# A change to a kernel

A Trainium2 kernel in raw Bass. Each change is traced through the code before it is run; then its result is given, and at the end why.

## The inputs

From the reference program:

~~~python
D_MODEL = 1024
BATCH = 1
SEQ = 1024
DEPTH = 1
DEC_BATCH = 8
DEC_SEQ = 8
PAST_LEN = 1024
PAGE_SIZE = 128
M_HEADS = 4
M_DQK = 128
M_DV = D_MODEL // M_HEADS
M_CHUNK = 64
A_HEADS = 16
A_KV = 4
A_HD = D_MODEL // A_HEADS
A_GROUP = A_HEADS // A_KV
WINDOW = 128
WIN_CACHE = min(WINDOW, PAST_LEN)
D_FF = 4 * D_MODEL
EPS = 1e-6
F_BIAS = 3.0
_SIZES = (M_HEADS * M_DQK, M_HEADS * M_DQK, M_HEADS * M_DV, M_HEADS * M_DV, M_HEADS, M_HEADS,
          A_HEADS * A_HD, A_KV * A_HD, A_KV * A_HD, D_MODEL, D_MODEL)
D_IN = 2 * M_HEADS * M_DQK + 2 * M_HEADS * M_DV + 2 * M_HEADS + A_HEADS * A_HD + 2 * A_KV * A_HD + 2 * D_MODEL
kernel_name = 'hybrid_mlstm_swa_sink_decoder_step'
_drawn_inputs = setup_inputs
def setup_inputs(seed: int = 0) -> dict:
    key = jax.random.key(seed)
    ks = jax.random.split(key, 20)
    nrm = lambda k, shape, scale: jax.random.normal(k, shape, jnp.float32) * scale
    b_i = nrm(ks[9], (DEPTH, M_HEADS), 0.1)
    b_f = F_BIAS + nrm(ks[10], (DEPTH, M_HEADS), 0.5)
    return {
        'x_prompt': nrm(ks[0], (BATCH, SEQ, D_MODEL), 1.0),
        'x_sample': nrm(ks[1], (DEC_BATCH, DEC_SEQ, D_MODEL), 1.0),
        'state_C': nrm(ks[2], (DEPTH, DEC_BATCH, M_HEADS, M_DQK, M_DV), 0.3),
        'state_n': nrm(ks[3], (DEPTH, DEC_BATCH, M_HEADS, M_DQK), 1.0),
        'state_m': jax.random.uniform(ks[4], (DEPTH, DEC_BATCH, M_HEADS), jnp.float32, -1.0, 1.0),
        'cache_k': nrm(ks[5], (DEPTH, DEC_BATCH, WIN_CACHE, A_KV, A_HD), 1.0),
        'cache_v': nrm(ks[6], (DEPTH, DEC_BATCH, WIN_CACHE, A_KV, A_HD), 1.0),
        'norm_attn': 1.0 + nrm(ks[7], (DEPTH, D_MODEL), 0.02),
        'w_in': nrm(ks[8], (DEPTH, D_MODEL, D_IN), D_MODEL ** -0.5),
        'b_gate': jnp.concatenate([b_i, b_f], axis=-1),
        'mlstm_norm': 1.0 + nrm(ks[11], (DEPTH, M_HEADS * M_DV), 0.02),
        'sinks': nrm(ks[12], (DEPTH, A_HEADS), 0.5),
        'w_out': nrm(ks[13], (DEPTH, D_MODEL, D_MODEL), D_MODEL ** -0.5),
        'norm_mlp': 1.0 + nrm(ks[14], (DEPTH, D_MODEL), 0.02),
        'w_up': nrm(ks[15], (DEPTH, D_MODEL, D_FF), D_MODEL ** -0.5),
        'w_down': nrm(ks[16], (DEPTH, D_FF, D_MODEL), D_FF ** -0.5),
        'norm_final': 1.0 + nrm(ks[17], (D_MODEL,), 0.02),
    }
def setup_inputs(seed=0):
    import zlib
    import numpy as np
    out = dict(_drawn_inputs(seed))
    spreads = {}
    factors = {'mlstm_norm': 21.572, 'sinks': 200.0, 'norm_mlp': 9.047, 'norm_final': 23.528}
    for name, (base, spread) in spreads.items():
        noise = np.random.default_rng([zlib.crc32(name.encode()), seed]).standard_normal(out[name].shape)
        drawn = base * np.exp(spread * noise) if base else spread * noise
        out[name] = __import__('jax').numpy.asarray(drawn.astype(out[name].dtype))
    for name, factor in factors.items():
        out[name] = (out[name] * factor).astype(out[name].dtype)
    return out
~~~

## The kernel

This version passes the check below. Parts that the changes do not touch are left out, as marked.

~~~python
from contextlib import ExitStack
import concourse.bass as bass
from concourse import mybir
F32 = mybir.dt.float32
F32R = mybir.dt.float32r
I32 = mybir.dt.int32
ALU = mybir.AluOpType
ACT = mybir.ActivationFunctionType
P = 128
D = 1024
SEQ = 1024
NSEQ = 8
DSEQ = 8
T = SEQ + NSEQ * DSEQ
NT = (T + P - 1) // P
KT = D // P
# ... lines 17 to 25 left out
EPS = 1e-6
# ... lines 27 to 33 left out
C_AK = C_AQ + D
C_AV = C_AK + NKV * HD
C_GA = C_AV + NKV * HD
C_GB = C_GA + D
# ... lines 38 to 40 left out
QK_SCALE = float(DK) ** -0.5
ATT_SCALE = float(HD) ** -0.5
NG = FF // WCOLS
def rows_of(i):
    return P if i < NT - 1 else T - P * (NT - 1)
# ... lines 46 to 52 left out
    return out
BLOCKS = block_list()
NPROJ = len(BLOCKS) - 4
NATURAL = ("v", "av", "out")
def n_units(b):
    return NT if BLOCKS[b][0] in NATURAL else 2 * len(CHUNKS)
def side_by_side(b, u):
    return b > 0 and BLOCKS[b][0] in ("v", "av") and u == NT - 1
V_ADDS = [b for b in range(NPROJ) if side_by_side(b, NT - 1)]
FIRST_UNIT = [sum(n_units(x) for x in range(b)) for b in range(NPROJ + 1)]
PROJ_UNITS = FIRST_UNIT[NPROJ]
OUT_UNITS = 4 * NT
B_MLP = len(BLOCKS)
RING = 3
SPLIT_AT = 3
WARM = 14
NB = SEQ // P
# ... lines 70 to 75 stand in the diff
UP_ORDER = [(0, 1), (0, 2), (1, 1), (1, 2), (0, 0), (1, 0)]
HT = SEQ // 2
HB = HT // P
HD2 = D // 2
LAST = NG - 1
A11, A12, A22, A21, S1, S2, S3, S4 = 0, 1, 2, 3, 3, 4, 5, 6
B11, B12, B21, B22, T1, T2, T3, T4 = range(8)
PLACE = ["P5 0", "P5 1", "P5 2", "P5 3", "P1 0", "N 0", "P1 1", "N 1", "P1 2", "P7 0", "P7 1", "P1 3", "P7 2", "P7 3",
         "P2 0", "P6 0", "P6 1", "P2 1", "P6 2", "P6 3", "P2 2", "P4 0", "P4 1", "P2 3", "P4 2", "P4 3",
         "P3 0", "P3 1", "P3 2", "P3 3"]
BY_POOL = [x for x in PLACE if x[:2] in ("P1", "P2")]
BY_DVE = [x for x in PLACE if x[:2] not in ("P1", "P2")]
DN_UNITS, DN_READS, DN_COPIES = len(PLACE), len(BY_DVE), len(BY_POOL)
BANKS = 8
LAST_BANKS = (4, 5, 6, 7, 2, 3)
def up_unit_of(g, u):
    return (FIRST_ORDER if isinstance(g, int) and g == 0 else UP_ORDER)[u]
def unit_bank(g, u):
    return (0, 1, 2, 3, 6, 7)[u] if isinstance(g, int) and g == 0 else (6, 7, 0, 1, 2, 3)[u]
def hid_parts(g, u):
# ... lines 96 to 101 left out
    else:
        if c0 < HT:
            out.append((A11 * HT + c0, c0, min(cn, HT - c0)))
        if isinstance(g, int) and g == LAST and c0 + cn > HT:
# ... lines 106 to 108 left out
def tile_of(t):
    return t % NT if t < 2 * NT else DN_ORDER[t % NT]
def units_of(first, last):
    return [(b, u) for b in range(first, last + 1) for u in range(n_units(b))]
def spread(units, slots):
    n, out, at = sum(slots), [], 0
    for k in range(len(slots)):
        upto = -(-len(units) * sum(slots[:k + 1]) // n)
        out.append(units[at:upto])
        at = upto
# ... lines 119 to 121 left out
SAMPLE_AT = ORDER.index(NT - 1)
# ... lines 123 to 127 left out
    out, at = [], 1
# ... lines 129 to 144 left out
def pairs_before(s):
    p, x = divmod(s, NT)
    return p * PAIRS + sum(len(pairs_in(y)) for y in range(x))
# ... lines 148 to 151 left out
ATT_UNITS = [sum(len(x) for x in y) for y in (FILL_P0, FILL_SS, FILL_P1)]
BANK_OF, BANK_BEFORE, _used = [], [], {}
for _n in range(PROJ_UNITS):
    _at = _n - ATT_FIRST
    in_prompt = 0 <= _at < ATT_UNITS[0] or ATT_UNITS[0] + ATT_UNITS[1] <= _at < sum(ATT_UNITS)
# ... lines 157 to 164 left out
def layer_kernel(nc, x_prompt, x_sample, state_C, state_n, state_m, cache_k, cache_v, norm_attn, w_in, b_gate,
# ... lines 166 to 180 left out
    with ctx:
# ... lines 182 to 186 left out
        def sem(name):
            return ctx.enter_context(nc.semaphore(name))
# ... lines 189 to 194 left out
        gain_b = sb("gain_b", [P, D])
# ... lines 196 to 201 left out
        stat = sb("stat", [P, 3, NT])
        rstd = sb("rstd", [P, 3, NT])
        neghalf = sb("neghalf", [P, 2])
# ... lines 205 to 207 left out
        with ExitStack() as s:
            a = scope_alloc(s)
            x2 = a("x2", [P, NT, D])
# ... lines 211 to 219 left out
            with ExitStack() as s2:
                a2 = scope_alloc(s2)
                ybuf = a2("ybuf", [P, 2, D])
                junk2 = a2("junk2", [P, D])
# ... lines 224 to 229 left out
        with ExitStack() as s:
            a = scope_alloc(s)
            xin = a("xin", [P, 3, D])
            xn = a("xn", [P, 2, D])
            junk = a("junk", [P, D])
# ... lines 235 to 307 left out
        gain_in = sem("gain_in")
        const_in = sem("const_in")
        consts = sem("consts")
        norm_sq = sem("norm_sq")
        norm_rs = sem("norm_rs")
# ... lines 313 to 318 left out
        gemm_v = sem("gemm_v")
        free_v = sem("free_v")
# ... lines 321 to 396 left out
        hi_done = sem("hi_done")
        sq_done = sem("sq_done")
        lo_done = sem("lo_done")
        up_lo = sem("up_lo")
        t_f = sem("t_f")
        t_h = sem("t_h")
        t_l = sem("t_l")
        s_f = sem("s_f")
        s_h = sem("s_h")
        s_l = sem("s_l")
        free_c = sem("free_c")
        c_added = sem("c_added")
        joined = sem("joined")
        halves = sem("halves")
        lowered = sem("lowered")
        y_out = [sem(f"y_out{n}") for n in range(2)]
# ... lines 413 to 418 stand in the diff
            return t[:, b % 2, k * n:(k + 1) * n]
        def w_stat(t, b, k, tile):
            return w_view(t, b, k)[:, tile * P:(tile + 1) * P]
        def part_cols(b, half):
            n = BLK if b == 0 else KT * WCOLS
            return slice(0, n) if half is None else slice(half * (n // 2), (half + 1) * (n // 2))
        def mq(p, hh, at):
            return hT[:, p * GRP + hh, at]
        def mk(p, hh, at):
            return hT[:, p * GRP + 2 + hh, at]
        def half_view(n, rows):
            return bank[n][:, :].rearrange("p (k t) -> p k t", t=P)[:, :, 0:rows]
        RAW_DMAS = [{"aq": 4, "mo": 4, "ga": 4, "gb": 4, "out": 2}.get(x[0], 1) for x in BLOCKS]
        RAW_DMAS[0] = 1
        RAW_AT = [16 * sum(RAW_DMAS[b % 2:b + 1:2]) for b in range(B_MLP)]
        RAW_ALL = RAW_AT[-2:]
        def by_group(v):
            return v.rearrange("t (g c) -> t g c", g=GRP)
        def cols(i):
            return slice(i * P, i * P + rows_of(i))
# ... lines 439 to 455 left out
        def made(g, name):
            return g * DN_UNITS + (OUT_UNITS + PLACE.index(name) + 1)
        def read(g, n):
            return g * DN_READS + (OUT_UNITS + n)
# ... lines 460 to 465 left out
        def _(sp):
            def load_block(b):
# ... lines 468 to 478 left out
                elif kind in ("v", "mk", "mq", "av", "ak"):
# ... lines 480 to 482 left out
                elif kind == "out":
# ... lines 484 to 504 left out
            sp.dma_start(gain_b[:, :], norm_attn[0].partition_broadcast(P)).then_inc(gain_in, 16)
# ... lines 506 to 562 left out
            def mlstm(p):
# ... lines 564 to 572 left out
                for x in range(S_PER):
# ... lines 574 to 580 left out
                    elif p:
# ... lines 582 to 605 left out
            def sampled(fills):
# ... lines 607 to 632 left out
                for s in range(NSEQ):
                    at = slice(s * DSEQ, (s + 1) * DSEQ)
# ... lines 635 to 650 left out
            sp.dma_start(gain_b[:, :], norm_mlp[0].partition_broadcast(P)).then_inc(gain_in, 16)
            load_block(NPROJ + 1)
            sp.wait_ge(mg_lo, NT)
            for i in range(NT):
                sp.dma_start(x2[0:rows_of(i), i, :], x_rows(i)).then_inc(x2_in[i], 16)
# ... lines 656 to 659 left out
                             w_up_k[:, :, bass.ds(g * WCOLS, WCOLS)]).then_inc(raw_in[0], 16)
            def dn_dma(g):
                sp.dma_start(raw[:, 1, 0:2 * D].rearrange("p (k c) -> p k c", k=2),
                             w_dn_k[:, bass.ds(2 * g, 2), :]).then_inc(raw_in[1], 16)
            sp.wait_ge(gemm_v, 3 * NT)
            up_dma(0)
            sp.wait_ge(gemm_v, OUT_UNITS)
            dn_dma(0)
            with sp.Fori(1, NG) as g:
                sp.wait_ge(gemm_a, g * UP_UNITS + PROJ_UNITS)
                up_dma(g)
                sp.wait_ge(gemm_v, g * DN_UNITS + OUT_UNITS)
                dn_dma(g)
            sp.wait_ge(c_added, LAST * DN_COPIES)
            sp.dma_start(gain_b[:, :], norm_final.partition_broadcast(P)).then_inc(gain_in, 16)
            sp.wait_ge(free_v, read(LAST, 2))
# ... lines 676 to 686 stand in the diff
            sp.wait_ge(cin_out[1], 2 * 16 * PAIRS)
            sp.wait_ge(out_dma, 16 * (2 * NSEQ + 2 + 2 + 2 * NSEQ))
            sp.wait_ge(y_out[0], 16 * ((NT + 1) // 2 + 1))
            sp.wait_ge(y_out[1], 16 * (NT // 2))
        @block.tensor
        def _(pe):
            def tr(out, in_, rows):
                return nc.tensor.transpose(out, in_, ident[0:rows, 0:rows])
            def norm_transposes(t, src):
                i = t % NT
                rows = rows_of(i)
                pe.wait_ge(norm_xn, t + 1)
                for h in range(2):
                    n = 2 * t + h
                    if n >= 4:
                        pe.wait_ge(norm_lo, n - 3)
# ... lines 703 to 821 left out
            def ml_pair(s, g):
# ... lines 823 to 831 left out
                for half in range(2):
                    rows = slice(32 * half, 32 * half + 32)
# ... lines 834 to 874 left out
            def at_scores(u):
# ... lines 876 to 878 left out
                for g in range(2):
                    for qb in range(2):
                        k0, k1 = (64 * qb if i else P), 192 + 64 * qb
                        for half in range(2):
                            at, q = slice(64 * half, 64 * half + 64), slice(64 * qb, 64 * qb + 64)
# ... lines 884 to 894 left out
            def at_values(pair):
# ... lines 896 to 898 left out
                elif pair:
                    pe.wait_ge(at_o, pair)
                u = 2 * pair + 1
                for kb in range(2):
                    if kb:
                        pe.wait_ge(at_p1, u + 1)
                    elif i:
# ... lines 906 to 921 left out
            def ss_scores(b):
# ... lines 923 to 926 left out
                for kv in range(NKV):
                    p, half = divmod(kv, 2)
                    at = slice(64 * half, 64 * half + 64)
# ... lines 930 to 940 left out
            def ss_values(b):
# ... lines 942 to 945 left out
                for x in range(2):
                    for kv in range(NKV):
                        rows, at = slice(32 * kv, 32 * kv + 32), slice(kv * HD, kv * HD + HD)
# ... lines 949 to 1030 left out
            for cq in range(4):
                b = NPROJ + cq
                pe.wait_ge(w_lo_done, b + 1)
                for i in range(NT):
# ... lines 1035 to 1037 left out
                    if m >= out_ring(m):
                        pe.wait_ge(free_v, m - out_ring(m) + 1)
                    step = 0
                    if i == NT - 1:
# ... lines 1042 to 1048 left out
                        if cq == 3:
                            norm_transposes(NT + i - 2, ybuf)
# ... lines 1051 to 1060 left out
                    if cq == 3 and i >= 2:
                        norm_transposes(NT + i - 2, ybuf)
            def up_unit(g, u):
                tile, c = up_unit_of(g, u)
                c0, cn = CHUNKS[c]
                if not isinstance(g, int) or g:
                    name = PLACE[DN_UNITS - BANKS + u]
                    if name in BY_DVE:
                        pe.wait_ge(free_v, read(g, BY_DVE.index(name) + 1 - DN_READS))
                    else:
                        pe.wait_ge(free_c, g * DN_COPIES + (BY_POOL.index(name) + 1 - DN_COPIES))
# ... lines 1072 to 1083 left out
            def take_bank(g, name):
                m = PLACE.index(name)
# ... lines 1086 to 1088 left out
                elif m < 6:
                    if later:
                        pe.wait_ge(free_v, read(g, BY_DVE.index(PLACE[DN_UNITS - 6 + m]) + 1 - DN_READS))
                elif m < BANKS:
                    pe.wait_ge(free_a, g * UP_UNITS + (PROJ_UNITS + (m - 6 if later else m - 2) + 1))
                elif PLACE[m - BANKS] in BY_DVE:
                    pe.wait_ge(free_v, read(g, BY_DVE.index(PLACE[m - BANKS]) + 1))
                else:
                    pe.wait_ge(free_c, g * DN_COPIES + (BY_POOL.index(PLACE[m - BANKS]) + 1))
# ... lines 1098 to 1105 left out
            def sampled_rows(out, half):
                for k in range(2):
                    for w in (w_hi, w_lo):
                        last = nc.tensor.matmul(out[:, :], smp[:, k, :],
                                                w[:, 1, k * D + half * HD2:k * D + (half + 1) * HD2],
# ... lines 1111 to 1151 left out
            def last_down():
                g = LAST
                pe.wait_ge(w_lo_done, g + (B_MLP + 1))
                pe.wait_ge(lo_done, g * UP_UNITS + 4)
                for n, i in enumerate(DN_ORDER):
                    if n == 1:
                        pe.wait_ge(lo_done, g * UP_UNITS + UP_UNITS)
                    for half in range(2):
                        d = 2 * n + half
                        if d < 2:
                            pe.wait_ge(free_v, read(g, d - 1))
                        elif d < len(LAST_BANKS):
                            pe.wait_ge(free_a, g * UP_UNITS + PROJ_UNITS + (0, 1, 4, 5)[d - 2] + 1)
                        else:
                            pe.wait_ge(free_v, read(g, d - len(LAST_BANKS) + 1))
# ... lines 1167 to 1180 left out
            norm_transposes(2 * NT - 2, ybuf)
            pe.wait_ge(norm_lo, 2 * (NT + 6))
            up_unit(0, 1)
            norm_transposes(2 * NT - 1, ybuf)
# ... lines 1185 to 1188 left out
            with pe.Fori(1, LAST) as g:
                up(g)
                down(g)
            up(LAST)
            last_down()
        @block.scalar
        def _(act):
            chain = [0]
            def link(ins):
                chain[0] += 1
                ins.then_inc(act_chain, 1)
                act.wait_ge(act_chain, chain[0])
            def split(b, half=None):
                act.wait_ge(raw_in[b % 2], RAW_AT[b])
                at = part_cols(b, half)
                nc.scalar.activation(w_hi[:, b % 2, at], raw[:, b % 2, at], ACT.Copy)\
                    .then_inc(w_hi_half if half == 0 else w_hi_done, 1)
            def square(t, src, to):
                rows = rows_of(tile_of(t))
                if t:
                    act.wait_ge(norm_sq, t)
                ins = nc.scalar.activation(to[0:rows, :], src, ACT.Square,
                                           accum_out=stat[0:rows, t // NT, t % NT:t % NT + 1])
                ins.then_inc(norm_sq, 1)
            def round_x(t):
                i = t % NT
                for h in range(2):
# ... lines 1216 to 1219 left out
                    nc.scalar.activation(xT_hi[:, 4 * h:4 * h + 4, cols(i)], half_view(4 + n % 4, rows_of(i)),
                                         ACT.Copy).then_inc(norm_hi, 1)
            def second_half(b, src):
                if V_ADDS.index(b):
                    act.wait_ge(v_added, V_ADDS.index(b))
                return nc.scalar.activation(sig[0:NS, 0, 0:WCOLS], src[NS:P, 0:WCOLS], ACT.Copy)
            def read_unit(b, u):
# ... lines 1227 to 1230 left out
                if kind == "v":
                    r = rows_of(u)
                    off = 8 if b == 0 else 0
                    if b == 0:
                        nc.scalar.activation(gnat[0:r, u, :], src[0:r, 0:8], ACT.Copy)
# ... lines 1236 to 1239 left out
                    ins = nc.scalar.activation(dst, src[0:r, off:off + DV], ACT.Copy)
# ... lines 1241 to 1243 left out
                elif kind == "av":
# ... lines 1245 to 1248 left out
                    ins = nc.scalar.activation(avn[0:r, u, :], src[0:r, 0:WCOLS], ACT.Copy)
# ... lines 1250 to 1252 left out
                elif kind == "ak":
                    tile, (c0, cn) = u // 3, CHUNKS[u % 3]
                    nc.scalar.activation(akT[:, tile, c0:c0 + cn], src[:, 0:cn], ACT.Copy).then_inc(free_a, 1)
                elif kind in ("mk", "mq", "aq"):
# ... lines 1257 to 1265 left out
                    else:
                        dst = (mk if kind == "mk" else mq)(BLOCKS[b][1], tile, slice(c0, c0 + cn))
                    nc.scalar.activation(dst, src[:, 0:cn], ACT.Copy,
                                         scale=QK_SCALE if kind == "mq" else 1.0).then_inc(free_a, 1)
                else:
# ... lines 1271 to 1276 left out
                    nc.scalar.activation(sig[:, m % 2, 0:cn], src[:, 0:cn], ACT.Tanh, scale=0.5).then_inc(free_a, 1)
            def gate_rows_act():
# ... lines 1279 to 1290 left out
                link(nc.scalar.activation(row_t[:, :], row_f[:, :], ACT.Abs))
                link(nc.scalar.activation(row_t[:, :], row_t[:, :], ACT.Exp, scale=-1.0))
                nc.scalar.activation(row_t[:, :], row_t[:, :], ACT.Ln, bias=1.0).then_inc(gate_ln, 1)
            def gate_exps():
                act.wait_ge(gate_arg, 1)
                nc.scalar.activation(row_t[:, :], row_t[:, :], ACT.Exp).then_inc(gate_exp, 1)
                nc.scalar.activation(q4[64:64 + MH, :], row_m[:, :], ACT.Exp, scale=-1.0).then_inc(gate_exp, 1)
# ... lines 1298 to 1302 left out
            def ml_keys(s):
# ... lines 1304 to 1312 left out
                for hh in range(2):
                    ins = nc.scalar.activation(kw[0:n, s % 2, hh, :], bank[4][0:n, hh * P:(hh + 1) * P], ACT.Copy,
                                               scale=nat[0:n, i, 3, 2 * p + hh:2 * p + hh + 1])
                ins.then_inc(ml_kw, 1)
            def ml_second(s):
# ... lines 1318 to 1325 left out
                nc.scalar.activation(hh_b[0:n, s % 2, :, 0, :], by_group(bank[6][0:n, 0:DV]), ACT.Copy,
                                     scale=small[0:n, s % 2, 2:3]).then_inc(ml_h0, 1)
                for hh in range(2):
# ... lines 1329 to 1331 left out
                    ins = nc.scalar.activation(by_group(hjunk[0:n, :]), hh_b[0:n, s % 2, :, hh, :], ACT.Square,
                                               accum_out=small[0:n, s % 2, 4 + hh:5 + hh])
                    ins.then_inc(ml_ss, 1)
            def ml_third(s):
# ... lines 1336 to 1338 left out
                nc.scalar.activation(hT[:, p * GRP:(p + 1) * GRP, cols(i)], half_view(3, n), ACT.Copy)\
# ... lines 1340 to 1366 left out
            def at_exps(u):
# ... lines 1368 to 1371 left out
                for x in range(GRP):
                    g = x % 2
                    ins = nc.scalar.activation(prob[:, u % 2, x, :], score_bank(u, x // 2)[:, g * 256 + P:g * 256 + 256],
                                               ACT.Exp, bias=ast[:, u % 2, 2, x:x + 1], scale=ATT_SCALE,
                                               accum_out=ast[:, u % 2, 4, x:x + 1])
                ins.then_inc(at_e, 1)
            def at_copy(u):
# ... lines 1379 to 1381 left out
                nc.scalar.activation(pT[:, u % 2, 0, :], bank[6][:, :], ACT.Copy).then_inc(at_pc, 1)
            def at_out(pair):
                i, p, _ = at_unit(2 * pair)
                act.wait_ge(at_v, pair + 1)
                nc.scalar.activation(aqT[:, p * GRP:(p + 1) * GRP, cols(i)], half_view(7, P), ACT.Copy).then_inc(at_o, 1)
            def ss_keys(b):
# ... lines 1388 to 1390 left out
                nc.scalar.activation(kcT[:, b % 2, :, :], bank[3][:, 0:256].rearrange("c (p w) -> c p w", p=2),
                                     ACT.Copy).then_inc(sk_e, 1)
            def ss_exps(b):
                act.wait_ge(ss_m, b + 1)
                nc.scalar.activation(sst[:, b % 2, 3:4], sst[:, b % 2, 3:4], ACT.Exp)
                nc.scalar.activation(sprob[:, b % 2, :], sprob[:, b % 2, :], ACT.Exp, bias=sst[:, b % 2, 2:3],
                                     scale=ATT_SCALE, accum_out=sst[:, b % 2, 4:5]).then_inc(ss_e, 1)
            def ss_pT(b):
# ... lines 1399 to 1401 left out
                nc.scalar.activation(spT[:, 0, :], bank[5][:, 0:P], ACT.Copy)
                nc.scalar.activation(spT[0:64, 1, :], bank[5][0:64, P:2 * P], ACT.Copy).then_inc(ss_te, 1)
            def ss_out(b):
                act.wait_ge(ss_ot, b + 1)
                for half in range(2):
                    at = slice(64 * half, 64 * half + 64)
                    src = bank[7][at, 0:P].rearrange("c (p h r) -> c p h r", p=2, h=2)[:, :, half, :]
                    dst = aqT[at, :, SEQ + b * DSEQ:SEQ + (b + 1) * DSEQ]
                    for p in range(2):
                        ins = nc.scalar.activation(dst[:, p * GRP:(p + 1) * GRP, :],
                                                   src[:, p, :].rearrange("c (g t) -> c g t", g=GRP), ACT.Copy)
# ... lines 1413 to 1433 left out
            def sampled_act(fills):
                act.wait_ge(ko_t, 2)
                nc.scalar.activation(kout[:, 0, :], bank[5][:, 0:256], ACT.Copy).then_inc(ko_e, 1)
                nc.scalar.activation(kout[0:64, 1, :], bank[6][0:64, 0:256], ACT.Copy).then_inc(ko_e, 1)
# ... lines 1438 to 1450 left out
            def square_x(i):
                act.wait_ge(x_in[i % 3], 16 * (i // 3 + 1))
                square(i, xin[0:rows_of(i), i % 3, :], junk)
            square_x(0)
            act.wait_ge(raw_first, 32)
            nc.scalar.activation(w_hi[:, 0, part_cols(0, 0)], raw[:, 0, part_cols(0, 0)], ACT.Copy).then_inc(w_first, 1)
# ... lines 1457 to 1459 left out
            nc.scalar.activation(w_hi[:, 0, part_cols(0, 1)], raw[:, 0, part_cols(0, 1)], ACT.Copy).then_inc(w_hi_done, 1)
# ... lines 1461 to 1483 left out
            nc.scalar.activation(xm[:, 0, :, :], hT[:, :, cols(0)], ACT.Copy).then_inc(mg_hi, 1)
            fill([last])
            act.wait_ge(gemm_a, PROJ_UNITS)
            for i in range(1, NT):
# ... lines 1488 to 1492 left out
                nc.scalar.activation(to, hT[:, :, cols(i)], ACT.Copy).then_inc(mg_hi, 1)
# ... lines 1494 to 1496 left out
            def split_mlp(raw_n, slot):
                act.wait_ge(raw_in[slot], raw_n)
                n = KT * WCOLS
                nc.scalar.activation(w_hi[:, slot, 0:n], raw[:, slot, 0:n], ACT.Copy).then_inc(w_hi_done, 1)
            for i in range(NT):
                t = NT + i
                act.wait_ge(free_v, 3 * NT + i + 1)
                square(t, x2[0:rows_of(i), i, :], junk2)
# ... lines 1505 to 1509 left out
            def split_hid(g, u):
                tile, parts, m = hid_parts(g, u)
                c0 = CHUNKS[up_unit_of(g, u)[1]][0]
                for to, at, n in parts:
                    ins = nc.scalar.activation(a_hi[:, to:to + n], relu[:, u % 2, at - c0:at - c0 + n], ACT.Square)
                if m:
                    ins = nc.scalar.activation(smp[:, tile, 0:m], relu[:, u % 2, SEQ - c0:SEQ - c0 + m], ACT.Square)
                ins.then_inc(hi_done, 1)
            def round_sum(g, n):
                act.wait_ge(s_f, g * 4 + (n - S1 + 1))
                nc.scalar.activation(a_hi[:, n * HT:(n + 1) * HT], sf[:, n, :], ACT.Copy).then_inc(s_h, 1)
            def read_up(g):
                sums = not isinstance(g, int) or g < LAST
                for u in range(UP_UNITS):
# ... lines 1524 to 1533 left out
                    if u == 2 and sums:
                        act.wait_ge(t_f, g * 4 + 4)
                        nc.scalar.activation(t_hi[:, :], tf[:, :], ACT.Copy).then_inc(t_h, 1)
# ... lines 1537 to 1541 left out
            def copy_product(g, name):
                e = BY_POOL.index(name)
# ... lines 1544 to 1547 left out
                nc.scalar.activation(gain_b[:, at:at + HD2], bank[PLACE.index(name) % BANKS][:, :],
                                     ACT.Copy).then_inc(free_c, 1)
            def read_down(g):
                round_sum(g, S4)
                copy_product(g, "P1 0")
                copy_product(g, "P1 1")
                copy_product(g, "P1 2")
                copy_product(g, "P1 3")
                split_mlp(g * 16 + (RAW_ALL[0] + 32), 0)
                copy_product(g, "P2 0")
                copy_product(g, "P2 1")
                copy_product(g, "P2 2")
                copy_product(g, "P2 3")
            read_up(0)
            act.wait_ge(norm_xn, 2 * NT)
            read_down(0)
            with act.Fori(1, LAST) as g:
# ... lines 1565 to 1576 stand in the diff
            def link(ins):
                chain[0] += 1
                ins.then_inc(dve_chain, 1)
                dve.wait_ge(dve_chain, chain[0])
            def split(b, half=None):
                if half == 0:
                    dve.wait_ge(w_hi_half, b - 1)
                else:
                    dve.wait_ge(w_hi_done, b + 1)
                at = part_cols(b, half)
                ins = nc.vector.tensor_tensor(w_lo[:, b % 2, at], raw[:, b % 2, at], w_hi[:, b % 2, at].bitcast(F32),
                                              ALU.subtract)
                if half != 0:
                    ins.then_inc(w_lo_done, 1)
            def normalise(t, src, dst, wait_slot):
                i = t % NT
                rows = rows_of(tile_of(t))
                dve.wait_ge(norm_rs, t + 1)
                wait_slot()
                return nc.vector.scalar_tensor_tensor(dst[0:rows, i % 2, :], src, rstd[0:rows, t // NT, i:i + 1],
                                                      gain_b[0:rows, :], ALU.mult, ALU.mult)
            def norm_tile(t, src, dst):
                def slot():
                    if t % NT >= 2:
                        dve.wait_ge(norm_tp, 2 * (t - 1))
                normalise(t, src, dst, slot).then_inc(norm_xn, 1)
# ... lines 1603 to 1611 left out
            def gate_scans():
                dve.wait_ge(gate_ln, 1)
                dve.wait_ge(consts, 3)
                link(nc.vector.scalar_tensor_tensor(row_f[:, :], row_f[:, :], 0.0, row_t[:, :], ALU.min, ALU.subtract))
                nc.vector.tensor_tensor_scan(row_b[:, :], row_r[:, :], row_f[:, :], 0.0, ALU.mult, ALU.add)
                nc.vector.tensor_tensor_scan(row_m[:, 0:SEQ], row_f[:, 0:SEQ], row_i[:, 0:SEQ], 0.0, ALU.add, ALU.max)
                for b in range(NSEQ):
                    at = slice(SEQ + b * DSEQ, SEQ + (b + 1) * DSEQ)
                    ins = nc.vector.tensor_tensor_scan(row_m[:, at], row_f[:, at], row_i[:, at], sm_rows[:, b:b + 1],
                                                       ALU.add, ALU.max)
                link(ins)
                nc.vector.tensor_tensor(q4[0:MH, :], row_i[:, :], row_b[:, :], ALU.subtract)
                link(nc.vector.tensor_tensor(row_x[:, :], row_b[:, :], row_m[:, :], ALU.subtract))
# ... lines 1625 to 1667 left out
            def ml_weigh(s):
# ... lines 1669 to 1672 left out
                nc.vector.tensor_tensor(w, bank[5][0:n, 0:256].rearrange("s (h t) -> s h t", h=2)[:, :, 0:n], w,
                                        ALU.mult).then_inc(ml_sw, 1)
            def ml_norm(s):
                n = rows_of(tile_of_step(s))
                dve.wait_ge(ml_rs, s + 1)
                for hh in range(2):
                    v = hh_b[0:n, s % 2, :, hh, :]
                    ins = nc.vector.tensor_scalar(v, v, small[0:n, s % 2, 6 + hh:7 + hh], None, ALU.mult)
                ins.then_inc(ml_hn, 1)
            def sampled_states(p, g):
                hh, j = divmod(g, 4)
                dve.wait_ge(ml_su, PAIRS * p + g + 1)
                for half in range(2):
                    b = 4 * half + j
                    v = Cin[:, hh, b, :]
                    ins = nc.vector.scalar_tensor_tensor(v, v, dec[:, 2 * p + hh, 8 + b:9 + b], bank[4 + half][:, 0:VA],
                                                         ALU.mult, ALU.add)
                ins.then_inc(ml_sc, 1)
            def ml_second(s):
# ... lines 1692 to 1694 left out
                link(nc.vector.tensor_tensor(small[0:n, s % 2, 2:4], small[0:n, s % 2, 0:2],
# ... lines 1696 to 1699 left out
                nc.vector.tensor_scalar(hh_b[0:n, s % 2, :, 1, :], by_group(bank[7][0:n, 0:DV]), small[0:n, s % 2, 3:4], None,
                                        ALU.mult).then_inc(ml_h1, 1)
                if i < NT - 1:
# ... lines 1703 to 1708 left out
                    for hh in range(2):
                        if i == 0:
                            ins = nc.vector.tensor_copy(Cst[:, p, hh, :], bank[4 + hh][:, 0:VA])
                        else:
                            ins = nc.vector.scalar_tensor_tensor(Cst[:, p, hh, :], Cst[:, p, hh, :],
                                                                 dec[:, 2 * p + hh, i:i + 1], bank[4 + hh][:, 0:VA],
                                                                 ALU.mult, ALU.add)
# ... lines 1716 to 1754 left out
            def at_mask(u):
# ... lines 1756 to 1769 left out
                link(ins)
# ... lines 1771 to 1773 left out
                link(ins)
# ... lines 1775 to 1777 left out
                link(nc.vector.scalar_tensor_tensor(by_half(1), by_half(0), ATT_SCALE, sk, ALU.mult, ALU.max))
                nc.vector.tensor_scalar(st[:, 2, :], st[:, 1, :], -1.0, None, ALU.mult)
                nc.vector.tensor_tensor(by_half(3), sk, by_half(1), ALU.subtract).then_inc(at_m, 1)
            def at_divide(u):
                dve.wait_ge(at_e, u + 1)
                st = ast[:, u % 2]
                link(nc.vector.tensor_tensor(st[:, 5, :], st[:, 4, :], st[:, 3, :], ALU.add))
                link(nc.vector.reciprocal(st[:, 5, :], st[:, 5, :]))
                v = prob[:, u % 2, :, :]
                nc.vector.tensor_tensor(v, v, st[:, 5, :].unsqueeze(2).broadcast_to([P, GRP, P]),
                                        ALU.mult).then_inc(at_p, 1)
            def ss_mask(b):
# ... lines 1790 to 1796 left out
                for x, lo, hi, m in ((0, 0, WIN, 0), (5, WIN, WIN + 64, own)):
                    ins = nc.vector.tensor_tensor_reduce(out=sprob[:, b % 2, lo:hi], in0=bank[4][:, lo:hi],
                                                         in1=smask[:, m:m + hi - lo], scale=1.0, scalar=-BIG,
                                                         op0=ALU.add, op1=ALU.max, accum_out=st[:, x:x + 1])
                link(ins)
                link(nc.vector.tensor_tensor(st[:, 0:1], st[:, 0:1], st[:, 5:6], ALU.max))
                link(nc.vector.scalar_tensor_tensor(st[:, 1:2], st[:, 0:1], ATT_SCALE, sink_s[:, :], ALU.mult, ALU.max))
                nc.vector.tensor_scalar(st[:, 2:3], st[:, 1:2], -1.0, None, ALU.mult)
                nc.vector.tensor_tensor(st[:, 3:4], sink_s[:, :], st[:, 1:2], ALU.subtract).then_inc(ss_m, 1)
            def ss_divide(b):
                dve.wait_ge(ss_e, b + 1)
                st = sst[:, b % 2]
                link(nc.vector.tensor_tensor(st[:, 5:6], st[:, 4:5], st[:, 3:4], ALU.add))
                link(nc.vector.reciprocal(st[:, 5:6], st[:, 5:6]))
                v = sprob[:, b % 2, :]
                nc.vector.tensor_scalar(v, v, st[:, 5:6], None, ALU.mult).then_inc(ss_p, 1)
            def ss_gather(b):
# ... lines 1814 to 1816 left out
                if b == 0:
                    link(nc.vector.memset(o2[:, :], 0.0))
                for kv in range(NKV):
                    at = slice(32 * kv, 32 * kv + 32)
# ... lines 1821 to 1858 left out
            def gated(b, u):
# ... lines 1860 to 1866 left out
                if kind == "mo":
                    link(nc.vector.tensor_scalar(g, g, 1.0, mnorm[:, j:j + 1], ALU.add, ALU.mult))
                    nc.vector.tensor_tensor(h, h, g, ALU.mult).then_inc(sg_use, 1)
                elif kind == "ga":
                    dve.wait_ge(sg_use, m - 5)
                    nc.vector.scalar_tensor_tensor(h, g, 1.0, h, ALU.add, ALU.mult).then_inc(sg_use, 1)
                else:
# ... lines 1874 to 1877 left out
                    link(nc.vector.scalar_tensor_tensor(a, g, 1.0, a, ALU.add, ALU.mult))
                    nc.vector.scalar_tensor_tensor(h, a, 0.5, h, ALU.mult, ALU.add).then_inc(sg_use, 1)
            dve.wait_ge(gain_in, 16)
# ... lines 1881 to 1898 left out
            link(nc.vector.tensor_scalar(mnorm[:, :], mnorm[:, :], 0.25, None, ALU.mult))
# ... lines 1900 to 1923 left out
            def split_mlp(count, slot):
                dve.wait_ge(w_hi_done, count)
                n = KT * WCOLS
                nc.vector.tensor_tensor(w_lo[:, slot, 0:n], raw[:, slot, 0:n], w_hi[:, slot, 0:n].bitcast(F32),
                                        ALU.subtract).then_inc(w_lo_done if slot else up_lo, 1)
            for cq in range(4):
                for i in range(NT):
# ... lines 1931 to 1936 left out
                    if m == 0:
                        nc.vector.memset(x2[NS:P, NT - 1, :], 0.0)
                    dve.wait_ge(gemm_v, m + 1)
                    v = x2[0:r, i, cq // 2 * 512:cq // 2 * 512 + 512]
                    ins = nc.vector.tensor_tensor(v, bank[m % out_ring(m)][0:r, :], v, ALU.add)
                    if i == NT - 1:
                        link(ins)
                        ins = nc.vector.tensor_tensor(v, bank[m % out_ring(m)][NS:P, :], v, ALU.add)
                    ins.then_inc(free_v, 1)
                    if cq < 3:
                        continue
                    if i == 1:
                        dve.wait_ge(gain_in, 32)
                    if i >= 1:
                        norm_tile(NT + i - 1, x2[:, i - 1, :], ybuf)
# ... lines 1952 to 1955 left out
            norm_tile(2 * NT - 1, x2[0:rows_of(NT - 1), NT - 1, :], ybuf)
            rest_x(2 * NT - 2)
            rest_x(2 * NT - 1)
            def rest_sum(n):
                at = slice(n * HT, (n + 1) * HT)
# ... lines 1961 to 1979 left out
            def hidden(g):
                sums = not isinstance(g, int) or g < LAST
                if not sums:
                    dve.wait_ge(c_added, LAST * DN_COPIES - 4)
                    link(nc.vector.tensor_tensor(e6[:, :, :], e6[:, :, :], e1[:, :, :], ALU.add))
                for u in range(UP_UNITS):
# ... lines 1986 to 1988 left out
                    nc.vector.tensor_tensor(hf[:, tile, c0:c0 + cn], relu[:, u % 2, 0:cn], relu[:, u % 2, 0:cn],
                                            ALU.mult).then_inc(sq_done, 1)
# ... lines 1991 to 2030 left out
            def join(u):
                lo, hi = x2[:, HB:2 * HB, 0:HD2], x2[:, HB:2 * HB, HD2:D]
                if u == 0:
                    link(nc.vector.tensor_tensor(hi, hi, e6[:, :, :], ALU.add))
                elif u == 3:
                    nc.vector.tensor_tensor(lo, lo, hi, ALU.add).then_inc(joined, 1)
                elif u == 4:
                    nc.vector.tensor_tensor(e6[:, :, :], e6[:, :, :], e5[:, :, :], ALU.add).then_inc(joined, 1)
            def add(g, name, v, first=False):
                dve.wait_ge(gemm_v, made(g, name))
                src = bank[PLACE.index(name) % BANKS][:, :]
                if first:
                    nc.vector.tensor_copy(v, src).then_inc(free_v, 1)
                else:
                    nc.vector.tensor_tensor(v, src, v, ALU.add).then_inc(free_v, 1)
            def half_of(i, half):
                return x2[:, i, half * HD2:(half + 1) * HD2]
# ... lines 2048 to 2065 left out
            def accumulate(n):
                i = DN_ORDER[n]
                for half in range(2):
                    d = 2 * n + half
                    dve.wait_ge(gemm_v, LAST * DN_UNITS + OUT_UNITS + d + 1)
                    v = half_of(i, half)
                    if i < HB:
                        dve.wait_ge(halves, HB * half + i + 1)
                    nc.vector.tensor_tensor(v, bank[LAST_BANKS[d % len(LAST_BANKS)]][:, :], v, ALU.add).then_inc(free_v, 1)
            def fold():
                dve.wait_ge(folded, 16)
                v = x2[0:NS, NT - 1, :]
                nc.vector.tensor_tensor(v, hf[0:NS, 0, 0:D], v, ALU.add).then_inc(folded_in, 1)
            hidden(0)
            collect(0)
            with dve.Fori(1, LAST) as g:
                hidden(g)
                collect(g)
            hidden(LAST)
            hi = x2[:, HB:2 * HB, HD2:D]
            dve.wait_ge(joined, 1)
            link(nc.vector.tensor_tensor(hi, hi, e5[:, :, :], ALU.add))
            dve.wait_ge(gain_in, 48)
            def final(n):
                i = DN_ORDER[n]
                def slot():
                    if n >= 2:
                        dve.wait_ge(y_out[n % 2], 16 * (n // 2))
# ... lines 2094 to 2115 stand in the diff
        def _(pool):
            chain = [0]
            def link(ins):
                chain[0] += 1
                ins.then_inc(pool_chain, 1)
                pool.wait_ge(pool_chain, chain[0])
            def keep_where(t, pattern, base, ch, op, fill):
                return nc.gpsimd.affine_select(out=t, in_=t, compare_op=op, fill=fill, base=base, pattern=pattern,
                                               channel_multiplier=ch)
            nc.gpsimd.memset(neghalf[:, :], -0.5)
            link(nc.gpsimd.memset(ident[:, :], 0.0))
            keep_where(ident[:, :], [[-1, P]], 0, 1, ALU.not_equal, 1.0).then_inc(consts, 1)
            def rms(t):
                rows = rows_of(tile_of(t))
                pool.wait_ge(norm_sq, t + 1)
                v = rstd[0:rows, t // NT, t % NT:t % NT + 1]
                link(nc.gpsimd.tensor_scalar(v, stat[0:rows, t // NT, t % NT:t % NT + 1], 1.0 / D, EPS,
                                             ALU.mult, ALU.add))
                nc.gpsimd.tensor_tensor(v, v, neghalf[0:rows, 0:1], ALU.pow).then_inc(norm_rs, 1)
            for t in range(NT):
                rms(t)
# ... lines 2137 to 2139 left out
            link(nc.gpsimd.memset(causal[:, :], BIG))
            keep_where(causal[:, :], [[1, P]], 0, -1, ALU.is_ge, -BIG)
            link(keep_where(causal8[:, :], [[1, 64]], 0, -1, ALU.is_ge, -BIG))
            c8 = causal8[:, :].rearrange("s (b t) -> s b t", t=DSEQ)
            keep_where(c8, [[-DSEQ, NSEQ], [0, DSEQ]], 0, 1, ALU.is_ge, -BIG)
            link(keep_where(seq_ind[:, :], [[-DSEQ, NSEQ]], 0, 1, ALU.is_ge, 0.0))
            link(keep_where(seq_ind[:, :], [[DSEQ, NSEQ]], DSEQ - 1, -1, ALU.is_ge, 0.0))
# ... lines 2147 to 2149 left out
            link(nc.gpsimd.memset(row_r[:, :], 1.0))
# ... lines 2151 to 2155 left out
            def ml_query(s):
# ... lines 2157 to 2163 left out
                if i < NT - 1:
                    nc.gpsimd.tensor_tensor(qs[:, s % 2, :, 0:n], hT[:, p * GRP:p * GRP + 2, cols(i)], bc[:, s % 2, 2:4, 0:n],
                                            ALU.mult).then_inc(ml_qs, 1)
                    return
                for hh in range(2):
                    dst = qz[:, hh, :, :].rearrange("c a (j x) -> c a j x", x=40)[:, :, :, 0:DSEQ]
                    ins = nc.gpsimd.tensor_tensor(dst, mq(p, hh, cols(i)).rearrange("c (a j t) -> c a j t", a=2, t=DSEQ),
                                                  bc[:, s % 2, 2 + hh, 0:n].rearrange("c (a j t) -> c a j t", a=2, t=DSEQ),
                                                  ALU.mult)
                ins.then_inc(ml_qs, 1)
            def ml_keys(s):
# ... lines 2175 to 2179 left out
                for hh in range(2):
                    ins = nc.gpsimd.tensor_tensor(kwz[:, hh, :, :],
                                                  kw[0:n, s % 2, hh, :].unsqueeze(1).broadcast_to([n, 4, DK]),
                                                  seq_ind[:, 0:4].unsqueeze(2).broadcast_to([n, 4, DK]),
                                                  ALU.mult)
                ins.then_inc(ml_kz, 1)
            def ml_rms(s):
# ... lines 2187 to 2189 left out
                link(nc.gpsimd.tensor_scalar(v, small[0:n, s % 2, 4:6], 1.0 / DV, EPS, ALU.mult, ALU.add))
                nc.gpsimd.tensor_tensor(v, v, neghalf[0:n, :], ALU.pow).then_inc(ml_rs, 1)
# ... lines 2192 to 2209 left out
            link(nc.gpsimd.memset(smask[0:DSEQ, :], 0.0))
# ... lines 2211 to 2213 left out
            link(keep_where(new, [[-1, MASKW - WIN]], own, 1, ALU.is_ge, -BIG))
            keep_where(new, [[1, MASKW - WIN]], -own, 0, ALU.is_ge, -BIG).then_inc(mask_made, 1)
            nc.gpsimd.memset(nbig[:, :], -BIG).then_inc(consts, 1)
            link(nc.gpsimd.memset(amask[:, :], 1.0))
# ... lines 2218 to 2227 left out
            for t in range(NT, 2 * NT):
                rms(t)
            def add_product(g, name):
                e, q = BY_POOL.index(name), int(name[-1])
                pool.wait_ge(free_c, g * DN_COPIES + (e + 1))
                at = (e % 2) * HD2
                v = e1[:, q, :] if name[:2] == "P1" else x2[:, q, 0:HD2]
                nc.gpsimd.tensor_tensor(v, gain_b[:, at:at + HD2], v, ALU.add).then_inc(c_added, 1)
# ... lines 2236 to 2244 left out
                for q in range(4):
                    add_product(g, f"P2 {q}")
            link(nc.gpsimd.memset(e1[:, :, :], 0.0))
            pool.wait_ge(norm_tp, 4 * NT)
            pool.wait_ge(norm_sq, 2 * NT)
            lo, hi = x2[:, HB:2 * HB, 0:HD2], x2[:, HB:2 * HB, HD2:D]
            nc.gpsimd.tensor_tensor(lo, lo, hi, ALU.subtract).then_inc(lowered, 1)
            step(0)
            with pool.Fori(1, LAST) as g:
                step(g)
            pool.wait_ge(c_added, LAST * DN_COPIES)
            for q in range(HB):
                v = x2[:, q, 0:HD2]
                nc.gpsimd.tensor_tensor(v, v, e1[:, q, :], ALU.add).then_inc(halves, 1)
            pool.wait_ge(joined, 2)
            pool.wait_ge(lo_done, LAST * UP_UNITS + UP_UNITS)
# ... lines 2261 to 2268 stand in the diff
         (1, 1, WIN, NKV, HD), (1, 1, WIN, NKV, HD), (1, NSEQ, MH, DK, DV), (1, NSEQ, MH, DK), (1, NSEQ, MH),
         (1, NSEQ, WIN, NKV, HD), (1, NSEQ, WIN, NKV, HD)]
def kernel(**inputs):
    import numpy as _np
    import concourse.bacc as _bacc
    from concourse import mybir as _mybir
    from concourse.bass_utils import run_bass_kernel_spmd as _run
    nc = _bacc.Bacc("TRN2", target_bir_lowering=False, num_devices=1, dynamic_dma_scratch_size=1024)
    arrays, args = {}, []
    for name in _INS:
        a = _np.ascontiguousarray(inputs[name])
        arrays[f"in_{name}"] = a
        args.append(nc.dram_tensor(f"in_{name}", a.shape, _mybir.dt.from_np(a.dtype), kind="ExternalInput").ap())
    for i, shape in enumerate(_OUTS):
        args.append(nc.dram_tensor(f"out_{i}", shape, _mybir.dt.float32, kind="ExternalOutput").ap())
    layer_kernel(nc, *args)
    r = _run(nc, [arrays], core_ids=[0])
    return tuple(r.results[0][f"out_{i}"] for i in range(len(_OUTS)))
~~~

## The check

Each version is built for the chip and then run in the instruction-level simulator with its race detector on. The run must end, and the outputs must be finite and agree with the reference within bounds. A version can fail by a data race, a semaphore race, a deadlock, NaN or inf, wrong values, a read of memory that it has not written, or a refusal by the build. The simulator fills memory that was never written with NaN and refuses most reads of bytes that still belong to an earlier tile.

## Change 1, to the kernel above

~~~diff
--- before.py
+++ after.py
@@ -70,6 +70,7 @@
 MASKW = WIN + (2 * NSEQ - 1) * DSEQ
 UP_UNITS = 2 * len(CHUNKS)
 LAST_UNITS = 2 * NT
+Y_POOL = (1, 3, 5)
 DN_ORDER = [NT - 1, 0, 4, 1, 5, 2, 6, 3, 7]
 NS = NSEQ * DSEQ
 FIRST_ORDER = [(0, 0), (0, 1), (0, 2), (1, 1), (1, 2), (1, 0)]
@@ -413,6 +414,11 @@
         folded = sem("folded")
         folded_in = sem("folded_in")
         y_rdy = sem("y_rdy")
+        y_scaled = sem("y_scaled")
+        y_pool = sem("y_pool")
+        y_gained = sem("y_gained")
+        y_last = sem("y_last")
+        sq_half = sem("sq_half")
         out_dma = sem("out_dma")
         def w_view(t, b, k):
             n = WCOLS + 8 if b == 0 else WCOLS
@@ -676,11 +682,17 @@
             sp.dma_start(hf[0:NS, 0, 0:D], x2[NS:P, NT - 1, :]).then_inc(folded, 16)
             *sooner, i = DN_ORDER
             for n, t in enumerate(sooner):
-                sp.wait_ge(y_rdy, n + 1)
+                if n in Y_POOL:
+                    sp.wait_ge(y_pool, Y_POOL.index(n) + 1)
+                else:
+                    sp.wait_ge(y_rdy, n + 1 - sum(x < n for x in Y_POOL))
                 sp.dma_start(y_rows(t), ybuf[0:rows_of(t), n % 2, :]).then_inc(y_out[n % 2], 16)
             for half in range(2):
                 at = slice(half * 512, half * 512 + 512)
-                sp.wait_ge(y_rdy, NT + half)
+                if half:
+                    sp.wait_ge(y_last, 1)
+                else:
+                    sp.wait_ge(y_rdy, NT - len(Y_POOL))
                 sp.dma_start(y_rows(i)[:, at], ybuf[:, (NT - 1) % 2, at]).then_inc(y_out[(NT - 1) % 2], 16)
             sp.wait_ge(pc_out, 64)
             sp.wait_ge(cin_out[0], 2 * 16 * PAIRS)
@@ -1565,12 +1577,33 @@
                 read_up(g)
                 read_down(g)
             read_up(LAST)
+            def scale_row(n):
+                i = DN_ORDER[n]
+                act.wait_ge(norm_rs, 2 * NT + n + 1)
+                if n >= 2:
+                    act.wait_ge(y_out[n % 2], 16 * (n // 2))
+                nc.scalar.activation(ybuf[:, n % 2, :], x2[:, i, :], ACT.Copy,
+                                     scale=rstd[:, 2, n:n + 1]).then_inc(y_scaled, 1)
             for n, i in enumerate(DN_ORDER):
                 if i == NT - 1:
                     act.wait_ge(folded_in, 1)
-                else:
+                elif n < NT - 1:
                     act.wait_ge(free_v, read(LAST, 2 * n + 2))
-                square(2 * NT + n, x2[0:rows_of(i), i, :], junk2)
+                if n < NT - 1:
+                    square(2 * NT + n, x2[0:rows_of(i), i, :], junk2)
+                if n - 1 in Y_POOL:
+                    scale_row(n - 1)
+            act.wait_ge(norm_sq, 3 * NT - 1)
+            for half in range(2):
+                at = slice(half * 512, half * 512 + 512)
+                act.wait_ge(free_v, read(LAST, 2 * NT - 1 + half))
+                ins = nc.scalar.activation(junk2[:, at], x2[:, DN_ORDER[-1], at], ACT.Square,
+                                           accum_out=stat[:, 2 * half, NT - 1:NT])
+                ins.then_inc(norm_sq if half else sq_half, 1)
+            act.wait_ge(norm_rs, 3 * NT)
+            act.wait_ge(y_gained, 1)
+            nc.scalar.activation(ybuf[:, (NT - 1) % 2, 512:D], ybuf[:, (NT - 1) % 2, 512:D], ACT.Copy,
+                                 scale=rstd[:, 2, NT - 1:NT]).then_inc(y_last, 1)
         @block.vector
         def _(dve):
             chain = [0]
@@ -2094,22 +2127,21 @@
                 if n < NT - 1:
                     normalise(2 * NT + n, x2[0:rows_of(i), i, :], ybuf, slot).then_inc(y_rdy, 1)
                     return
+                slot()
+                dve.wait_ge(free_v, read(LAST, 2 * NT))
+                nc.vector.tensor_tensor(ybuf[:, n % 2, 512:D], x2[:, i, 512:D], gain_b[:, 512:D],
+                                        ALU.mult).then_inc(y_gained, 1)
                 dve.wait_ge(norm_rs, 3 * NT)
-                slot()
-                for half in range(2):
-                    at = slice(half * 512, half * 512 + 512)
-                    nc.vector.scalar_tensor_tensor(ybuf[:, n % 2, at], x2[:, i, at], rstd[:, 2, n:n + 1], gain_b[:, at],
-                                                   ALU.mult, ALU.mult).then_inc(y_rdy, 1)
+                nc.vector.scalar_tensor_tensor(ybuf[:, n % 2, 0:512], x2[:, i, 0:512], rstd[:, 2, n:n + 1],
+                                               gain_b[:, 0:512], ALU.mult, ALU.mult).then_inc(y_rdy, 1)
             accumulate(0)
             accumulate(1)
             accumulate(2)
             fold()
-            for n in range(2, NT):
-                if n > 2:
-                    accumulate(n)
-                if n <= 3:
-                    final(n - 2)
-                if n >= 3:
+            final(0)
+            for n in range(3, NT):
+                accumulate(n)
+                if n - 1 not in Y_POOL:
                     final(n - 1)
             final(NT - 1)
         @block.gpsimd
@@ -2261,8 +2293,21 @@
             for q in range(HB):
                 lo = x2[:, q, HD2:D]
                 nc.gpsimd.tensor_tensor(lo, lo, e6[:, q, :], ALU.add).then_inc(halves, 1)
-            for t in range(2 * NT, 3 * NT):
-                rms(t)
+            def scaled_by_gain(n):
+                pool.wait_ge(y_scaled, Y_POOL.index(n) + 1)
+                v = ybuf[:, n % 2, :]
+                nc.gpsimd.tensor_tensor(v, v, gain_b[:, :], ALU.mult).then_inc(y_pool, 1)
+            pool.wait_ge(gain_in, 48)
+            for n in range(NT - 1):
+                rms(2 * NT + n)
+                if n - 1 in Y_POOL:
+                    scaled_by_gain(n - 1)
+            v = rstd[:, 2, NT - 1:NT]
+            pool.wait_ge(sq_half, 1)
+            link(nc.gpsimd.tensor_scalar(v, stat[:, 0, NT - 1:NT], 1.0 / D, EPS, ALU.mult, ALU.add))
+            pool.wait_ge(norm_sq, 3 * NT)
+            link(nc.gpsimd.tensor_scalar(v, stat[:, 2, NT - 1:NT], 1.0 / D, v, ALU.mult, ALU.add))
+            nc.gpsimd.tensor_tensor(v, v, neghalf[:, 0:1], ALU.pow).then_inc(norm_rs, 1)
 _INS = ["x_prompt", "x_sample", "state_C", "state_n", "state_m", "cache_k", "cache_v", "norm_attn", "w_in", "b_gate",
         "mlstm_norm", "sinks", "w_out", "norm_mlp", "w_up", "w_down", "norm_final"]
 _OUTS = [(1, SEQ, D), (NSEQ, DSEQ, D), (1, 1, MH, DK, DV), (1, 1, MH, DK), (1, 1, MH),
~~~

### Trace

1. Hunks in order.
 - `Y_POOL = (1, 3, 5)` is added.
 - Five semaphores are added: `y_scaled`, `y_pool`, `y_gained`, `y_last`, `sq_half`.
 - SP: the waits before the output DMAs from `ybuf` are renumbered.
 - ACT: `scale_row` writes `ybuf` slot 1. The last tile is squared in two halves into `stat[:, 0, 8]` and `stat[:, 2, 8]`. A final scaling covers `ybuf[:, 0, 512:D]`.
 - DVE: `final(8)` is split in two, and finals 1, 3 and 5 are dropped.
 - Pool: it multiplies slot 1 by `gain_b`, and builds the last `rstd` in three operations.

2. Constants: T = 1088, NT = 9, HB = 4, DN_ORDER = [8,0,4,1,5,2,6,3,7]. Y_POOL therefore covers tiles 0, 1 and 2, which are full 128-row tiles, so the unrestricted `x2[:, i, :]` is sound. The last tile is 7, also full. The short tile 8 is n = 0 and still goes through `normalise` with 64 rows.

3. Do SP's counts match the increments of `y_rdy`? DVE runs `final(0)`, then for n = 3..8 runs `final(n-1)` unless n-1 is in Y_POOL, giving 2, 4, 6, 7, then `final(8)`. The values are 1, 2, 3, 4, 5, 6. SP waits at n=0 for 1, n=2 for 3-1 = 2, n=4 for 5-2 = 3, n=6 for 7-3 = 4, n=7 for 8-3 = 5, and at the last first half for 9-3 = 6. For n = 1, 3, 5 it waits for `y_pool` 1, 2, 3. All match.

4. Are the slot waits right? Slot 0 carries DMAs n = 0, 2, 4, 6 and two halves. `final(2)` waits for 16, `final(4)` for 32, `final(6)` for 48, `final(8)` for 64. SP's end wait is 16*(5+1) = 96, six DMAs. Slot 1 carries 1, 3, 5, 7: `scale_row(3)` waits for 16, `scale_row(5)` for 32, `final(7)` for 48, and the end wait is 64. Each new write follows the complete earlier store. Only the two final halves share a semaphore in flight, and their only wait is for the full total.

5. Is the first ACT write to slot 1, at n = 1 with no slot wait, ordered after the MLP transposes that read `ybuf`? It waits for `norm_rs` 2*9+2 = 20, which Pool gives after `pool.wait_ge(norm_tp, 4 * NT)` = 36, the full count of transposes. Those reads and the DVE writes before them are finished. Lines 224 to 229 are left out, so any sharing of that memory is not visible; the Trainium skill does not settle that.

6. Can the three engines wait in a circle? ACT at trip 2 does `square(20)` and then `scale_row(1)`. The latter needs `norm_rs` 20, which Pool gives in its trip 1. Pool at trip 2 does `rms(20)` before `scaled_by_gain(1)`, which waits for `y_scaled` 1. DVE's `final(2)` needs `norm_rs` 21, already raised before Pool waits for `y_scaled`. ACT's trip 4 needs `accumulate(4)`, which lies behind `final(2)`, whose slot wait is store 0. `scale_row(3)` needs store 1, hence `y_pool` 1 from Pool trip 2. Trip 6 is alike: `scale_row(5)` needs store 3, from Pool trip 4. DVE's `final(7)` needs store 5, produced after Pool trip 6, which needs only `square(24)` and `scale_row(5)`. No circle forms.

7. The data for these rows: ACT has waited for `free_v` at `read(LAST, 2n+2)` before squaring tile n, and the copy reads the same `x2`. `rstd[:, 2, n:n+1]` is covered by `norm_rs` 2*NT+n+1. Pool multiplies after `y_scaled`, and SP stores after `y_pool`. Product x * rstd * gain is kept.

8. `gain_b` for Pool: the third load comes after `c_added` reaches LAST*DN_COPIES, and Pool waits for `gain_in` 48 before the loop. Pool's own additions to `c_added` precede that wait in its code, so it does not block the load. DVE already waits for 48.

9. Last tile on ACT. Trip n = 8 takes neither wait nor square, and 7 is not in Y_POOL. `norm_sq` stands at 18+8 = 26, which is 3*NT-1, so the explicit wait is met and the previous `junk2` write is complete. Half 0 waits for `read(LAST, 17)`, the increment after d = 16. Half 1 waits for 18, after d = 17. Both fit `accumulate(8)`. The outputs `junk2[:, at]` and the two `stat` columns are disjoint. Half 1 raises `norm_sq` to 27.

10. Does reusing `stat[:, 0, 8]` collide with the first norm's use? Pool read it in `rms(8)` and linked that read; ACT has since waited for much later `norm_rs` values. All 128 rows are written before Pool reads, including 64 to 127 that the short tile never filled.

11. Pool's last value: `v = stat0/D + EPS` after `sq_half`, linked; then `v = stat2/D + v` after `norm_sq` 27, linked; then the power. That is (sum0+sum1)/D + EPS, with no missing link. The scalar `v` is [128,1] fp32 and SBUF-resident, read and replaced at the same element. `norm_rs` becomes 27 = 3*NT.

12. The last tile on DVE and ACT. DVE waits for slot 64 and `free_v` 18, closing its own read after write, and writes `ybuf[:, 0, 512:D]` = x*gain. The Trainium skill's Vector engine page warns that DRAIN does not make same-engine reads safe; here `free_v` carries the wait. The other half reads after `norm_rs` 27, which also implies d = 16 finished. ACT scales the upper half after `norm_rs` and `y_gained`, and SP stores it after `y_last`. Could this block `final(8)`? No: Pool's `norm_rs` 27 needs only ACT's squares, which do not wait for `y_gained`.

13. Legality: all new operands are fp32 SBUF and start at partition 0, so no two-quadrant input arises. Copy with a per-partition scale is already used in `ml_keys`, and the ScalarE page in the Trainium skill places copy in every table set. Pool touches no PSUM here. Five semaphores are small against the 256 on the core, of which some are reserved, though the total is in omitted lines.

14. The riskiest new access is ACT's first write of `ybuf` slot 1 without a slot wait, closed by `act.wait_ge(norm_rs, 2 * NT + n + 1)` behind Pool's `norm_tp` wait. The residual doubt is hidden allocation and the builder's view of the aliased scalar. The forecast is a pass.

Verdict before the run: it passes the check (chance of passing: 88 in 100).

### Result

The version passed the check. It also gave the right result on a Trainium2 chip.

## Why change 1 passed

A near version failed with a data race:

~~~text
RaceCondition: Single-core race (core 0)
READ(x2) without proper synchronization with prior op WRITE(x2) which is DVE instruction #1747, but this READ is only synchronized with DVE instructions through #1745.
Prior Instruction I-11926 : DVE TensorTensor wait:S[gemm_v]>=504 out=[dt.float32@x2_set+7680:[[9216, 128], [1, 512]]] in=[dt.float32@bank3_set:[[512, 128], [1, 512]], dt.float32@x2_set+7680:[[9216, 128], [1, 512]]] op=AluOpType.add  update:S[free_v]++1
[cut]
~~~

From that version to this one:

~~~diff
--- before.py
+++ after.py
@@ -2129,4 +2129,5 @@
                     return
                 slot()
+                dve.wait_ge(free_v, read(LAST, 2 * NT))
                 nc.vector.tensor_tensor(ybuf[:, n % 2, 512:D], x2[:, i, 512:D], gain_b[:, 512:D],
                                         ALU.mult).then_inc(y_gained, 1)
~~~

The easiest place to break is the new early multiply in `final(8)`: `nc.vector.tensor_tensor(ybuf[:, n % 2, 512:D], x2[:, i, 512:D], gain_b[:, 512:D], ALU.mult)`. It reads the half of `x2` that `accumulate(8)` writes before it on the same engine. In the old code `dve.wait_ge(norm_rs, 3 * NT)` stood before both of the reads of that row in `final(8)`, and that value needed ACT's square, which itself waits for DVE's `free_v`. The change moves one read ahead of that wait, so `dve.wait_ge(free_v, read(LAST, 2 * NT))` must carry the order.

The near version lacks only this line. Its message names a DVE TensorTensor add that writes 512 columns of `x2` at offset 7680 and ends in `S[free_v]++1`. 7680 = 7*1024 + 512, which is tile 7, upper half: the second add of `accumulate(8)`. The printed part of the message does not show the reader's instruction. It is the gain multiply: the added wait stands directly before it and cures the race, and the only later read of that row on the Vector engine takes columns 0 to 511. The rule, that program order on the Vector engine does not make a read after write safe, comes from the Trainium skill's Vector engine page and the message agrees. The other new paths are closed by ACT's `free_v` waits, `sq_half`, `norm_sq`, Pool's links, `gain_in`, `norm_rs`, `y_scaled`, `y_pool`, `y_gained`, `y_rdy`, `y_last` and the `y_out` slot waits.

The trace in hindsight. The forecast was right. Step 12 decided it: it named the DVE read after write and the `free_v` wait that the near version lacks. Step 14 instead ranked ACT's first write of `ybuf` slot 1 as riskiest; that write is closed by `norm_rs`, but the near run points to the multiply. Recounted: `y_rdy` 1 to 6, slot waits 16 to 64, end totals 96 and 64, `norm_sq` 26 then 27; all hold. Step 5 rested on left-out allocation lines, and step 14 left doubt about the builder and the aliased scalar `v`; the pass settles these for this build and simulator run, and the chip result was also right.

To carry over. When a Vector engine read is moved ahead of a cross-engine wait to start early, check whether that wait also ordered the read after the same engine's preceding write, and find the semaphore wait that now does so.
